# A change to a kernel

A Trainium2 kernel in Tile. Each change is traced through the code before it is run; then its result is given, and at the end why.

## The inputs

From the reference program:

~~~python
D_MODEL = 2048
BATCH = 1
SEQ = 512
DEPTH = 1
CHUNK = 64
HEAD_DIM = 128
N_MIXERS = 4
HEADS_PER_MIXER = D_MODEL // (N_MIXERS * HEAD_DIM)
D_GROUP = HEADS_PER_MIXER * HEAD_DIM
D_MIX = N_MIXERS * D_GROUP
DN_CONV = 4
B_PREV_CHUNKS = 8
REL_CLIP = 256
SWA_WINDOW = 128
C_PREV_CHUNKS = SWA_WINDOW // CHUNK
C_KV_HEADS = HEADS_PER_MIXER // 2
SGU_BLOCK = 128
D_FF = ((8 * D_MODEL // 3 + 127) // 128) * 128
FFN_CONV = 3
EPS = 1e-6
IN_SPLITS = ((D_GROUP,) * 4 + (HEADS_PER_MIXER,) * 2 + (D_GROUP,) * 3
             + (D_GROUP, C_KV_HEADS * HEAD_DIM, C_KV_HEADS * HEAD_DIM) + (D_GROUP, D_GROUP))
N_IN = sum(IN_SPLITS)
kernel_name = 'hybrid_parallel_group_streaming_encoder'
_first_inputs = setup_inputs
_narrow_inputs = setup_inputs
~~~

The reference program's inputs, by name, type and shape:

~~~text
x: float32 [1, 512, 2048]
c: float32 [1, 2048]
ada_w: float32 [1, 2048, 12288]
ada_b: float32 [1, 12288]
mix_pre_g: float32 [1, 2048]
mix_post_g: float32 [1, 2048]
w_in: float32 [1, 2048, 5640]
dn_conv_w: float32 [1, 4, 1536]
dn_a_log: float32 [1, 4]
dn_dt_bias: float32 [1, 4]
dn_norm_g: float32 [1, 128]
rel_bias: float32 [1, 4, 513]
sinks: float32 [1, 4]
sgu_norm_g: float32 [1, 512]
sgu_w: float32 [1, 4, 128, 128]
sgu_b: float32 [1, 4, 128]
w_out: float32 [1, 2048, 2048]
ffn_pre_g: float32 [1, 2048]
ffn_post_g: float32 [1, 2048]
ffn_w_up: float32 [1, 2048, 11008]
ffn_conv_w: float32 [1, 3, 5504]
ffn_conv_b: float32 [1, 5504]
ffn_w_down: float32 [1, 5504, 2048]
~~~

## The kernel

This version passes the check below. Parts that the changes do not touch are left out, as marked.

~~~python
import math
from contextlib import ExitStack
import numpy as np
import concourse.bass as bass
import concourse.tile as tile
from concourse import mybir
from concourse._compat import with_exitstack
F32 = mybir.dt.float32
F32R = mybir.dt.float32r
AF = mybir.ActivationFunctionType
ALU = mybir.AluOpType
AX = mybir.AxisListType
P = 128
T = 512
NTT = T // P
D = 2048
KT = D // P
H = 4
HD = 128
FF = 5504
NFT = FF // P
UW = 1024
EPS = 1e-6
NEG = -1e30
QK = HD ** -0.5
AQ, AK, AV, AG, AB, AA = 0, 512, 1024, 1536, 2048, 2052
BQ, BK, BV, CQ, CK, CV, DU, DV = 2056, 2568, 3080, 3592, 4104, 4360, 4616, 5128
CVW = 264
SHM, SCM, GTM, SHF, SCF, GTF = (i * D for i in range(6))
NG, NP, NB = 5, 4, 10
PLAIN = list(range(2 * NG * NP, NFT))
KSTEPS = [(0, 1), (2, 3), (4, 5), (6, 7), (8, 9, 10, 11), (12, 13, 14, 15)]
def cols(a, n):
    return list(range(a, a + n))
def plan_in():
    out = []
    for s, ks in enumerate(KSTEPS):
        for key, base in (("k", AK), ("q", AQ), ("v", AV), ("g", AG)):
# ... lines 39 to 47 left out
    allk = tuple(range(KT))
    def fm(key, base, n):
        for j in range(0, n, 2):
            us = [(allk[i:i + 4], cols(base + j * P, 256)) for i in range(0, KT, 4)]
            out.append(("FM", [(key, j), (key, j + 1)], allk, None, us))
    def tm(key, base):
        us = [(allk[i:i + 2], cols(base, 512)) for i in range(0, KT, 2)]
        out.append(("TM", key, allk, None, us))
# ... lines 56 to 63 left out
def plan_out():
    order = list(range(8)) + list(range(12, 16)) + list(range(8, 12))
    return [[(tuple(order[i:i + 2]), cols(cb * 512, 512)) for i in range(0, KT, 2)] for cb in range(4)]
def cross(k, c0, c1):
    return [((k,), c0 + c1), ((k + 1,), c1 + c0)]
def plan_up():
    plain = {}
    for pr in (PLAIN[:2], PLAIN[2:]):
        w = len(pr) * P
        nk = UW // w
        plain[pr[0]] = [
            [(tuple(range(i, i + nk)), cols(half * FF + pr[0] * P, w)) for i in range(0, KT, nk)]
            for half in range(2)
        ]
    fast = []
    for p in range(2):
        for n in range(NB):
            for j in range(NP):
                fast += cross(2 * (p * NP + j), cols(n * 512, 512), cols(FF + n * 512, 512))
    return plain, fast
def plan_down():
    fast = []
    for g in range(NG):
        for np_ in range(2):
            c0, c1 = cols(np_ * 1024, 512), cols(np_ * 1024 + 512, 512)
            for j in range(NP):
                fast += cross(2 * (g * NP + j), c0, c1)
    plain = [(tuple(PLAIN[:2]), cols(cb * 512, 512)) for cb in range(4)]
    plain += [(tuple(PLAIN[2:]), cols(h * 1024, 1024)) for h in range(2)]
    return fast, plain
def plan_ada():
    first = [cols(SCM + c * 256, 256) + cols(SHM + c * 256, 256) for c in range(8)]
    gtm = [cols(GTM + c * 512, 512) for c in range(4)]
    ff = [cols(SCF + c * 256, 256) + cols(SHF + c * 256, 256) for c in range(8)]
    gtf = [cols(GTF + c * 512, 512) for c in range(4)]
    return first + gtm + ff + gtf
class Packer:
    def __init__(self):
        self.units = []
    def add(self, unit):
        self.units.append(unit)
        return len(self.units) - 1
    def pack(self, w):
        out = np.zeros((len(self.units), P, UW), w.dtype)
        wv = w.reshape(w.shape[0] // P, P, w.shape[1])
        for i, (ks, cs) in enumerate(self.units):
            c0 = np.asarray(cs)
            blk = wv[list(ks)][:, :, c0]
            out[i, :, :len(ks) * len(cs)] = blk.transpose(1, 0, 2).reshape(P, -1)
        return out
def all_plans():
    pin, pout, pup, pdn, pada = Packer(), Packer(), Packer(), Packer(), Packer()
    gin = [(k, key, ks, s, [(pin.add(u), u) for u in us]) for k, key, ks, s, us in plan_in()]
    gout = [[(pout.add(u), u) for u in us] for us in plan_out()]
    plain, fast = plan_up()
    gup = {f: [[(pup.add(u), u) for u in us] for us in halves] for f, halves in plain.items()}, [pup.add(u) for u in fast]
    fast, plain = plan_down()
    gdn = [(pdn.add(u), u) for u in plain], [pdn.add(u) for u in fast]
    gada = [[(pada.add(((2 * i, 2 * i + 1), cs))) for i in range(8)] for cs in plan_ada()]
    return (pin, gin), (pout, gout), (pup, gup), (pdn, gdn), (pada, gada)
CST = [("ident", P), ("blk", P), ("top", P), ("bot", P), ("triB", P), ("tril", P), ("tri", 64), ("neg", 64), ("strict", 64), ("offd", 64)]
CSTO, _at = {}, 0
# ... lines 126 to 128 left out
NCST = _at
COLP = [("bsc", 16), ("bsh", 16), ("preg", 16), ("bscf", 16), ("bshf", 16), ("fpreg", 16), ("cond", 16),
# ... lines 131 to 135 left out
NCOL = _at
# ... lines 137 to 154 left out
    cst = np.concatenate([d[k] for k, _ in CST], axis=1)
# ... lines 156 to 166 left out
    (pin, _), (pout, _), (pup, _), (pdn, _), (pada, _) = all_plans()
    def col(v):
        v = np.asarray(v).reshape(-1, P)
        return v.T
    ab = i["ada_b"][0]
    cw = i["dn_conv_w"][0]
    fw = i["ffn_conv_w"][0]
# ... lines 174 to 187 left out
    cst, ali, x0 = host_consts()
# ... lines 189 to 200 left out
def trunk_kernel(ctx: ExitStack, tc: tile.TileContext, a: dict, out: bass.AP):
    nc = tc.nc
    (_, gin), (_, gout), (_, gup), (_, gdn), (_, gada) = all_plans()
    def pool(name, bufs, **kw):
        return tc.tile_pool(name=name, bufs=bufs, **kw)
    cp = ctx.enter_context(pool("cp", 1))
    hold = ExitStack()
    hp = hold.enter_context(pool("hp", 1, side="right"))
    wp = ctx.enter_context(pool("wp", NHL))
    sp = ctx.enter_context(pool("sp", 12))
    pp = ctx.enter_context(pool("pp", 4, space=bass.MemoryType.PSUM))
    dp = ctx.enter_context(pool("dp", 1, space=bass.MemoryType.DRAM))
    mixing = ExitStack()
    gp = mixing.enter_context(pool("gp", 1))
    tp = mixing.enter_context(pool("tp", NT_))
    scope = [ExitStack()]
    cur = [scope[0].enter_context(pool("ma", NM))]
    def new_scope(name, n):
        scope[0].close()
        scope[0] = ExitStack()
        cur[0] = scope[0].enter_context(pool(name, n))
    uid = [0]
    def nm(s):
        uid[0] += 1
        return f"{s}{uid[0]}"
    def mt(s="m", shape=(P, 512), dt=F32):
        return cur[0].tile(list(shape), dt, tag="m", name=nm(s))
    def tt_(s="t"):
        return tp.tile([P, 512], F32, tag="t", name=nm(s))
    def st(n, s="s"):
        return sp.tile([P, n], F32, tag=f"s{n}", name=nm(s))
    def acc(s="acc"):
        return pp.tile([P, 512], F32, tag="acc", name=nm(s))
    def mx(s="mx"):
        return pp.tile([P, 512], F32, tag="mx", name=nm(s))
    V, S, G, TE = nc.vector, nc.scalar, nc.gpsimd, nc.tensor
    cst = cp.tile([P, NCST], F32, name="cst")
    cs = {n: cst[:, o:o + w] for n, (o, w) in CSTO.items()}
    ident = cs["ident"]
    colp = cp.tile([P, NCOL], F32, name="colp")
    nc.sync.dma_start(out=colp, in_=a["colp"])
    def cv(n):
        o, w = COLO[n]
        return colp[:, o:o + w]
    ones = cp.tile([P, P], F32, name="ones")
    G.memset(ones, 1.0)
    epst = cp.tile([P, 1], F32, name="epst")
    G.memset(epst, EPS)
    def bc3(ap, n):
        return ap.unsqueeze(2).broadcast_to([ap.shape[0], ap.shape[1], n])
    def rep(ap, n):
        return ap.unsqueeze(1).broadcast_to([ap.shape[0], n, ap.shape[1]])
    def v4(ap):
        return ap.rearrange("p (a b) -> p a b", a=4)
    def v2(ap):
        return ap.rearrange("p (a b) -> p a b", a=2)
    def v8(ap):
        return ap.rearrange("p (a b) -> p a b", a=8)
    def rstd(ss, n, s="r"):
        w = ss.shape[1]
        sd = st(w, s + "d")
        S.activation(sd, ss, AF.Sqrt, bias=epst, scale=1.0 / n)
        r = st(w, s)
        V.reciprocal(r, sd)
        return r, sd
    def wunit(src, nk, w, own=True):
        raw = wraw() if own else araw()
        nc.sync.dma_start(out=raw[:, :nk * w], in_=src[:, :nk * w])
        step = max(1, 512 // w)
        out_ = []
        for j in range(0, nk, step):
            m = min(step, nk - j) * w
            hi = wp.tile([P, 512], F32R, tag="hi", name=nm("hi"))
            lo = wp.tile([P, 512], F32R, tag="lo", name=nm("lo"))
            split(raw[:, j * w:j * w + m], hi[:, :m], lo[:, :m])
            out_ += [(hi[:, i * w:(i + 1) * w], lo[:, i * w:(i + 1) * w]) for i in range(min(step, nk - j))]
        return out_
    def wraw():
        return wp.tile([P, UW], F32, tag="raw", name=nm("raw"), bufs=NRAW)
    def araw():
        return gp.tile([P, UW], F32, tag="ada", name=nm("ada"), bufs=NADA)
    def split(src, hi, lo):
        S.activation(hi, src, AF.Copy)
        V.tensor_tensor(lo, src, hi, ALU.subtract)
    def mm3(o, sh, sl, mh, ml, first, last):
        TE.matmul(o, sh, mh, start=first, stop=False)
        TE.matmul(o, sh, ml, start=False, stop=False)
        TE.matmul(o, sl, mh, start=False, stop=last)
    def hslot(kt, s):
        return (hp.tile([P, 512], F32R, tag=f"hh{kt}", name=nm(s + "h")),
                hp.tile([P, 512], F32R, tag=f"hl{kt}", name=nm(s + "l")))
    cond = cp.tile([P, 16], F32, name="cond")
    tc0 = st(16)
    S.activation(tc0, cv("cond"), AF.Tanh, scale=0.5)
    V.scalar_tensor_tensor(cond, tc0, 1.0, cv("cond"), ALU.add, ALU.mult)
    V.tensor_scalar(cond, cond, 0.5, None, ALU.mult)
    bsc1 = cp.tile([P, 16], F32, name="bsc1")
    V.tensor_scalar(bsc1, cv("bsc"), 1.0, None, ALU.add)
    bscf1 = cp.tile([P, 16], F32, name="bscf1")
    V.tensor_scalar(bscf1, cv("bscf"), 1.0, None, ALU.add)
    mixing_open = [True]
    def galloc(s, dt=F32):
        if mixing_open[0]:
            return gp.tile([P, 512], dt, tag="ga", name=nm(s), bufs=NGA)
        return mt(s, dt=dt)
    def gemv_unit(accs, eng, uidx, i, wide=True):
        if wide:
            raw = araw()
            nc.sync.dma_start(out=raw, in_=a["ada"][uidx])
        for j in range(2):
            c1 = cond[:, 2 * i + j:2 * i + j + 1]
            if wide:
                src = raw[:, j * 512:(j + 1) * 512]
            else:
                src = mt("ada")
                nc.sync.dma_start(out=src, in_=a["ada"][uidx][:, j * 512:(j + 1) * 512])
            if eng not in accs:
                accs[eng] = galloc("ga")
                if eng is V:
                    V.tensor_scalar(accs[eng], src, c1, None, ALU.mult)
                else:
                    S.activation(accs[eng], src, AF.Copy, scale=c1)
            elif eng is V:
                V.scalar_tensor_tensor(accs[eng], src, c1, accs[eng], ALU.mult, ALU.add)
            else:
                S.activation(src, src, AF.Copy, scale=c1)
                G.tensor_tensor(accs[eng], accs[eng], src, ALU.add)
    def join(accs):
        ts = list(accs.values())
        if len(ts) == 2:
            V.tensor_tensor(ts[0], ts[0], ts[1], ALU.add)
        return ts[0]
    def mod_cols(ga, bs1, bsh, g, c):
        ps = mx("gps")
        for j in range(4):
            TE.matmul(ps[:, j:j + 1], ga[:, j * P:(j + 1) * P], ones[:, 0:1], start=True, stop=True)
        ca = cp.tile([P, 2], F32, name=nm("ca"))
        cb = cp.tile([P, 2], F32, name=nm("cb"))
        sl = slice(2 * c, 2 * c + 2)
        V.tensor_tensor(ca, ps[:, 0:2], bs1[:, sl], ALU.add)
        V.tensor_tensor(ca, ca, g[:, sl], ALU.mult)
        V.tensor_tensor(cb, ps[:, 2:4], bsh[:, sl], ALU.add)
        return ca, cb
    xT = []
    for kt in range(KT):
        xT.append(hp.tile([P, 512], F32, tag=f"hl{kt}", name=nm("x")))
        nc.sync.dma_start(out=xT[kt], in_=a["xT"][kt])
    def x_norm():
        ps = mx("xss")
        for kt in range(KT):
            sq = tt_("sq")
            S.activation(sq, xT[kt], AF.Square)
            TE.matmul(ps, ones, sq, start=kt == 0, stop=kt == KT - 1)
        rB = gp.tile([P, 512], F32, name="rB")
        S.activation(rB, ps, AF.Sqrt, bias=epst, scale=1.0 / D)
        V.reciprocal(rB, rB)
        return rB
    rB = x_norm()
    hh, hl = [None] * KT, [None] * KT
    def make_h(kt, ca, cb):
        h_ = gp.tile([P, 512], F32, tag="xn", name=nm("xn"), bufs=NBR)
        G.tensor_tensor(h_, xT[kt], rB, ALU.mult)
        hh[kt] = hp.tile([P, 512], F32R, tag=f"hh{kt}", name=nm("hh"))
        S.activation(hh[kt], h_, AF.Identity, bias=cb, scale=ca)
        S.activation(h_, h_, AF.Identity, bias=cb, scale=ca)
        hl[kt] = hp.tile([P, 512], F32R, tag=f"hl{kt}", name=nm("hl"))
        G.tensor_tensor(hl[kt], h_, hh[kt], ALU.subtract)
    def mod_units(c):
        accs = {}
        for i in range(8):
            yield lambda i=i: gemv_unit(accs, (G, V, G, V, G, V, G, V)[i], gada[c][i], i, c > 0)
        def fin():
            ca, cb = mod_cols(join(accs), bsc1, cv("bsh"), cv("preg"), c)
            for j in range(2):
                make_h(2 * c + j, ca[:, j:j + 1], cb[:, j:j + 1])
        yield fin
    pace = [0, 0.0]
    def between():
        pace[1] += pace[0]
        while pace[1] >= 1:
            pace[1] -= 1
            bg_step()
    def fm_group(g, evict, ws=None):
        _, keys, ks, step, us = g
        n = len(keys)
        if len(us) == 1:
            (ui, (uk, uc)) = us[0]
            if ws is None:
                ws = wunit(a["w_in"][ui], len(uk), len(uc))
            for t in range(n):
                p_ = acc()
                o = slice(t * P, (t + 1) * P)
                for j, kt in enumerate(uk):
                    mm3(p_, ws[j][0][:, o], ws[j][1][:, o], hh[kt], hl[kt], j == 0, j == len(uk) - 1)
                evict(keys[t], p_, step)
            return
        ps = None
        for n_, (ui, (uk, uc)) in enumerate(us):
            ws = wunit(a["w_in"][ui], len(uk), len(uc), n_ % 2 == 0)
            between()
            if ps is None:
                ps = [acc() for t in range(n)]
            for j, kt in enumerate(uk):
                for t in range(n):
                    o = slice(t * P, (t + 1) * P)
                    mm3(ps[t], ws[j][0][:, o], ws[j][1][:, o], hh[kt], hl[kt], kt == ks[0], kt == ks[-1])
        for t in range(n):
            evict(keys[t], ps[t], step)
    def tm_mm(p_, sh, sl, wh, wl, first, last):
        TE.matmul(p_, sh, wh, start=first, stop=False)
        TE.matmul(p_, sh, wl, start=False, stop=False)
        TE.matmul(p_, sl, wh, start=False, stop=last)
    def tm_group(g, evict):
        _, key, ks, step, us = g
        ps = None
        for n_, (ui, (uk, uc)) in enumerate(us):
            w = len(uc)
            ws = wunit(a["w_in"][ui], len(uk), w, n_ % 2 == 0)
            between()
            if ps is None:
                ps = [acc() for _ in range(NTT)]
            order = [(j, tt) for j in range(len(uk)) for tt in range(NTT)]
            if len(us) == 1:
                order = [(j, tt) for tt in range(NTT) for j in range(len(uk))]
            for j, tt in order:
                kt = uk[j]
                sl = slice(tt * P, (tt + 1) * P)
                tm_mm(ps[tt][:, :w], hh[kt][:, sl], hl[kt][:, sl], ws[j][0], ws[j][1], kt == ks[0], kt == ks[-1])
        for tt in range(NTT):
            evict(key, tt, ps[tt], step)
    std = dp.tile([30, P, 512], F32, name="std")
    STG = {"g": 0, "bv": 4, "bk": 8, "dv": 12, "ck": 16, "bq": 18, "cq": 22, "du": 26}
    cvb = gp.tile([P, 4, CVW], F32, name="cvb")
    part = {}
    def ev_early_fm(key, ps, step):
        if step == 0:
            part[key] = mt("pa")
            S.activation(part[key], ps, AF.Copy)
        else:
            V.tensor_tensor(part[key], part[key], ps, ALU.add)
        if key[0] == "g" and step == len(KSTEPS) - 1:
            t = tt_("sg")
            x_ = part.pop(key)
            S.activation(t, x_, AF.Tanh, scale=0.5)
            V.scalar_tensor_tensor(t, t, 1.0, x_, ALU.add, ALU.mult)
            nc.sync.dma_start(out=std[STG["g"] + key[1]], in_=t)
    def ev_early_tm(key, tt, ps, step):
        if step == 0:
            S.activation(cvb[:, tt, :], ps[:, :CVW], AF.Copy)
        else:
            V.tensor_tensor(cvb[:, tt, :], cvb[:, tt, :], ps[:, :CVW], ALU.add)
    early = [g for g in gin if g[3] is not None]
    late = [g for g in gin if g[3] is None]
    first = list(mod_units(0))
    for f in first[:6]:
        f()
    ui, (uk, uc) = early[0][4][0]
    w0 = wunit(a["w_in"][ui], len(uk), len(uc))
    for f in first[6:]:
        f()
    nextc = 1
    for s, ks in enumerate(KSTEPS):
        gs = [g for g in early if g[3] == s]
        fs = []
        upto = (KSTEPS[s + 1][-1] + 1) // 2 if s + 1 < len(KSTEPS) else 8
        while nextc < upto:
            fs += list(mod_units(nextc))
            nextc += 1
        for i, g in enumerate(gs):
            if g[0] == "FM":
                fm_group(g, ev_early_fm, w0 if s == i == 0 else None)
            else:
                tm_group(g, ev_early_tm)
            n = -(-len(fs) // max(1, len(gs) - 2 - i))
            for f in fs[:n]:
                f()
            fs = fs[n:]
    nc.sync.dma_start(out=cst, in_=a["cst"])
    mixd = dp.tile([KT, P, 512], F32, name="mixd")
    sfd = dp.tile([2, D], F32, name="sfd")
    fcol = []
    ones_r = cp.tile([P, P], F32R, name="ones_r")
    S.activation(ones_r, ones, AF.Copy)
    accd = dp.tile([16, P, 512], F32, name="accd")
    def bg_units(cs_):
        for c in cs_:
            accs = {}
            for i in range(8):
                yield lambda c=c, i=i, accs=accs: gemv_unit(accs, (G, V)[i % 2] if c < 20 else V, gada[c][i], i, c < 20)
            yield lambda c=c, accs=accs: nc.sync.dma_start(out=accd[c - 8], in_=join(accs))
    def rtile(s, dt=F32):
        if mixing_open[0]:
            return gp.tile([P, 512], dt, tag="xn", name=nm(s), bufs=NBR)
        return mt(s, dt=dt)
    def bg_row(c):
        ga, gh, gl = rtile("ga"), rtile("gh", F32R), rtile("gl", F32R)
        nc.sync.dma_start(out=ga, in_=accd[c - 8])
        split(ga, gh, gl)
        ps = mx("gtps")
        TE.matmul(ps, ones_r, gh, start=True, stop=False)
        TE.matmul(ps, ones_r, gl, start=False, stop=True)
        return ps
    def gate_row(c, w, o):
        ps = bg_row(c)
        gt, pg = rtile("gt"), rtile("pg")
        sl = slice(o * 512, (o + 1) * 512)
        nc.sync.dma_start(out=gt, in_=a["gtb"][:, w * D + o * 512:w * D + (o + 1) * 512].partition_broadcast(P))
        nc.sync.dma_start(out=pg, in_=a["mpg" if w == 0 else "fpg"][0:1, sl].partition_broadcast(P))
        V.tensor_tensor(gt, gt, ps, ALU.add)
        V.tensor_tensor(gt, gt, pg, ALU.mult)
        return gt
    def ff_row(c):
        ps = bg_row(c)
        row = rtile("row")[0:1, :]
        V.tensor_copy(row, ps[0:1, :])
        o = slice((c - 12) * 256, (c - 11) * 256)
        nc.sync.dma_start(out=sfd[:, o].rearrange("a (o b) -> o a b", o=1), in_=row.rearrange("p (a b) -> p a b", a=2))
    def ff_cols():
        for w, bs in ((0, bscf1), (1, cv("bshf"))):
            f = cp.tile([P, 16], F32, name=nm("fcol"))
            nc.sync.dma_start(out=f, in_=sfd[w:w + 1, :].rearrange("o (k p) -> p (o k)", p=P))
            V.tensor_tensor(f, f, bs, ALU.add)
            if w == 0:
                V.tensor_tensor(f, f, cv("fpreg"), ALU.mult)
            fcol.append(f)
    bg = bg_units(range(8, 20))
    def bg_step(n=1):
        for _ in range(n):
            f = next(bg, None)
            if f is None:
                return
            f()
    tmt = {}
    def ev_late_fm(key, ps, step):
        n_, j = key
        t = tt_("lf")
        if n_ == "du":
            S.activation(t, ps, AF.Gelu_apprx_tanh)
            V.tensor_tensor(t, t, sgo[j], ALU.mult)
            put_mix(12 + j, t)
            return
        S.activation(t, ps, AF.Copy)
        nc.sync.dma_start(out=std[STG[n_] + j], in_=t)
    def ev_late_tm(key, tt, ps, step):
        t = tt_("lt")
        S.activation(t, ps, AF.Gelu_apprx_tanh if key == "dv" else AF.Copy)
        nc.sync.dma_start(out=std[STG[key] + tt], in_=t)
    def late_groups(name, rate):
        pace[0] = rate
        for g in late:
            if (g[1][0][0] if g[0] == "FM" else g[1]) == name:
                if g[0] == "FM":
                    fm_group(g, ev_late_fm)
                else:
                    tm_group(g, ev_late_tm)
    def staged(name, j):
        t = mt("sd")
        nc.sync.dma_start(out=t, in_=std[STG[name] + j])
        return t
    smallt = cp.tile([P, 12], F32, name="smallt")
    S.dma_start(out=smallt, in_=a["small"].partition_broadcast(P))
    def conv_silu2(key, ct):
        x_ = part.pop(key)
        y = mt("cv")
        w = cv("cw")
        V.tensor_scalar(y, x_, w[:, ct * 4 + 3:ct * 4 + 4], None, ALU.mult)
        for i in (2, 1, 0):
            d = 3 - i
            V.scalar_tensor_tensor(y[:, d:], x_[:, :T - d], w[:, ct * 4 + i:ct * 4 + i + 1], y[:, d:], ALU.mult, ALU.add)
        S.activation(x_, y, AF.Tanh, scale=0.5)
        V.scalar_tensor_tensor(y, x_, 1.0, y, ALU.add, ALU.mult)
        return y
    def s16(s):
        return cp.tile([P, 16], F32, name=nm(s))
    def ht(ap):
        return ap.rearrange("p (h t) -> p t h", h=4)
    beta, la, z, e_, pz, s2_ = s16("beta"), s16("la"), st(16, "z"), st(16, "e"), st(16, "pz"), st(16, "s2")
    S.activation(ht(beta), cvb[:, :, 256:260], AF.Tanh, scale=0.5)
    V.tensor_scalar(beta, beta, 0.5, 0.5, ALU.mult, ALU.add)
    V.tensor_tensor(ht(z), cvb[:, :, 260:264], rep(smallt[:, 4:8], 4), ALU.add)
    V.scalar_tensor_tensor(e_, z, -1.0, z, ALU.mult, ALU.max)
    S.activation(e_, e_, AF.Exp, scale=-1.0)
    V.tensor_scalar(pz, e_, 2.0, None, ALU.add)
    V.reciprocal(pz, pz)
    V.tensor_tensor(e_, e_, pz, ALU.mult)
    V.tensor_tensor(s2_, e_, e_, ALU.mult)
    V.tensor_scalar(pz, s2_, 1.0 / 17, 1.0 / 15, ALU.mult, ALU.add)
    for dn in (13, 11, 9, 7, 5, 3, 1):
        V.tensor_tensor(pz, pz, s2_, ALU.mult)
        V.tensor_scalar(pz, pz, 1.0 / dn, None, ALU.add)
    V.tensor_tensor(pz, pz, e_, ALU.mult)
    V.tensor_scalar(z, z, 0.0, None, ALU.max)
    V.scalar_tensor_tensor(la, pz, 2.0, z, ALU.mult, ALU.add)
    nea = st(4)
    S.activation(nea, smallt[:, 0:4], AF.Exp)
    V.tensor_scalar(nea, nea, -1.0, None, ALU.mult)
    V.tensor_tensor(v4(la), v4(la), bc3(nea, 4), ALU.mult)
    gps = mx("g")
    TE.matmul(gps[:, 0:16], cs["triB"], la, start=True, stop=True)
    TE.matmul(gps[:, 16:32], cs["blk"], la, start=True, stop=True)
    TE.matmul(gps[:, 32:48], cs["top"], la, start=True, stop=True)
    TE.matmul(gps[:, 48:64], cs["bot"], la, start=True, stop=True)
    ng_ = s16("ng")
    V.tensor_scalar(ng_, gps[:, 0:16], -1.0, None, ALU.mult)
    kd = s16("kd")
    V.tensor_tensor(kd, gps[:, 16:32], ng_, ALU.add)
    S.activation(kd, kd, AF.Exp)
    V.tensor_tensor(kd, kd, beta, ALU.mult)
    egl = cp.tile([P, 2, 16], F32, name="egl")
    S.activation(egl.rearrange("p a b -> p (a b)"), gps[:, 32:64], AF.Exp)
    kq = [[mt("kq").rearrange("p (m s c) -> p m s c", m=2, s=4) for _ in range(2)] for _ in range(H)]
    for key, base, c_, sl in (("k", 4, 0.5, slice(1, 3)), ("q", 0, 0.5 * QK, slice(0, 4, 3))):
        ebias = cp.tile([P, 1], F32, name=nm("ebias"))
        G.memset(ebias, EPS / (c_ * c_))
        for h in range(H):
            y = conv_silu2((key, h), base + h)
            sq = mt("sq")
            S.activation(sq, y, AF.Square)
            ssp = mx("ss")
            for tt in range(NTT):
                TE.matmul(ssp[:, tt:tt + 1], sq[:, tt * P:(tt + 1) * P], ones[:, 0:1], start=True, stop=True)
            nr = st(4, "nr")
            S.activation(nr, ssp[:, 0:4], AF.Sqrt, bias=ebias, scale=0.25 / (c_ * c_))
            V.reciprocal(nr, nr)
            G.tensor_tensor(v4(sq), rep(ident, 4), bc3(nr, P), ALU.mult)
            ps = mx("nB")
            TE.matmul(ps, ones, sq, start=True, stop=True)
            for m in range(2):
                i0 = y[:, m * 256:(m + 1) * 256].rearrange("p (m s c) -> p m s c", m=2, s=2)
                i1 = ps[:, m * 256:(m + 1) * 256].rearrange("p (m s c) -> p m s c", m=2, s=2)
                V.tensor_tensor(kq[h][m][:, :, sl, :], i0, i1, ALU.mult)
    def kqc(h, n, q):
        return kq[h][n // 4][:, (n // 2) % 2, ((1, 2), (0, 3))[q][n % 2], :]
    kpr = []
    for tt in range(NTT):
        ps = mx("kT")
# ... lines 637 to 644 left out
    for tt in range(NTT):
        ps = mx("vT")
        for h in range(H):
            TE.transpose(ps[:, h * P:(h + 1) * P], vT[h][:, tt * P:(tt + 1) * P], ident)
        t = mt("vt")
        S.activation(t, ps, AF.Copy, scale=0.5)
        vtm.append(t)
    attn, ktl = [], []
    kdc = mt("kdc").rearrange("p (g c) -> p g c", g=16)
    for hp_ in range(2):
        g8 = slice(8 * hp_, 8 * hp_ + 8)
        tl = mt("tl")
        V.tensor_tensor(v8(tl), rep(cs["tri"], 8), bc3(la[:, g8], 64), ALU.mult)
        gb = mx("gB")
        TE.matmul(gb, cs["blk"], tl, start=True, stop=True)
        dec = tl
        V.tensor_tensor(v8(dec), v8(gb), rep(cs["neg"], 8), ALU.add)
        V.tensor_tensor(v8(dec), v8(dec), bc3(ng_[:, g8], 64), ALU.add)
        S.activation(dec, dec, AF.Exp)
        V.tensor_tensor(v8(dec), v8(dec), bc3(beta[:, g8], 64), ALU.mult)
        prod = []
        for q in (1, 0):
            ps = mx("kk")
            for g in range(8):
                h, tt = 2 * hp_ + g // 4, g % 4
                for e in range(2):
                    TE.matmul(ps[64 * e:64 * e + 64, g * 64:(g + 1) * 64], kqc(h, 2 * tt + e, 0), kqc(h, 2 * tt + e, q),
                              start=True, stop=True)
            prod.append(ps)
        at = mt("at")
        V.tensor_tensor(at, prod[0], dec, ALU.mult)
        attn.append(at)
        V.tensor_tensor(v8(dec), v8(dec), rep(cs["strict"], 8), ALU.mult)
        kk = mt("kk")
        V.tensor_tensor(kk, prod[1], dec, ALU.mult)
        for b in range(4):
            r = slice(32 * b, 32 * b + 32)
            c = slice((b % 2) * 32, (b % 2) * 32 + 32)
            G.tensor_copy(kdc[r, g8, :], v8(kk)[r, :, c])
        V.tensor_tensor(v8(kk), v8(kk), rep(cs["offd"], 8), ALU.mult)
        ktl.append(kk)
    kdd = dp.tile([P, 16, 32], F32, name="kdd")
    S.dma_start(out=kdd, in_=kdc)
    for h in range(H):
        tl = mt("tg")
        V.tensor_tensor(v4(tl), rep(cs["triB"], 4), bc3(la[:, 4 * h:4 * h + 4], P), ALU.mult)
        gb = mx("gF")
        TE.matmul(gb, ones, tl, start=True, stop=True)
        S.activation(tl, gb, AF.Exp)
        for m in range(2):
            i1 = tl[:, m * 256:(m + 1) * 256].rearrange("p (m s c) -> p m s c", m=2, s=2)
            for sl in (slice(0, 4, 3), slice(1, 3)):
                V.tensor_tensor(kq[h][m][:, :, sl, :], kq[h][m][:, :, sl, :], i1, ALU.mult)
    kts = [mt("kts").rearrange("p (s c) -> p s c", s=16) for _ in range(2)]
    kv_ = kdd.rearrange("(b s) g c -> b g s c", b=4)
    for half in range(2):
        for b in range(4):
            p0 = half * 64 + b * 16
            for m in range(2):
                eng = S if half == 0 else nc.sync
                eng.dma_start(out=kts[m][p0:p0 + 16], in_=kv_[b, :, m * 16:(m + 1) * 16, :])
    x0t = mt("x0")
    nc.sync.dma_start(out=x0t, in_=a["x0"])
    xv = x0t.rearrange("p (i c) -> p i c", i=32)
    tmp = mt("tmpi").rearrange("p (i c) -> p i c", i=32)
    for j in range(31):
        n = 31 - j
        V.tensor_tensor(tmp[:, :n, :], bc3(kts[j // 16][:, j % 16, j + 1:32], 16),
                        xv[:, j:j + 1, :].broadcast_to([P, n, 16]), ALU.mult)
        V.tensor_tensor(xv[:, j + 1:, :], xv[:, j + 1:, :], tmp[:, :n, :], ALU.subtract)
    xtr = mt("xtr")
    xtv = xtr.rearrange("p (c i) -> p c i", c=16)
    V.tensor_copy(xtv, x0t.rearrange("p (i c) -> p c i", i=32))
    md = dp.tile([P, 16, 32], F32, name="md")
    mtd = dp.tile([P, 16, 32], F32, name="mtd")
    mdv = md.rearrange("(b i) g c -> b g i c", b=4)
    mtv = mtd.rearrange("(b c) g i -> b g c i", b=4)
    for half in range(2):
# ... lines 723 to 728 left out
    S.dma_start(out=mc.rearrange("p (g c) -> p g c", g=16), in_=md)
# ... lines 730 to 733 left out
        for src, dst in ((mc, mbd), (mtc, mtb)):
# ... lines 735 to 752 left out
    ngc = cp.tile([P, 1], F32, name="ngc")
# ... lines 754 to 757 left out
        tt, e = n // 2, n % 2
        ro = slice(64 * e, 64 * e + 64)
        ko = slice(64 - 64 * e, 128 - 64 * e)
        def gsl(h):
            o = ((h % 2) * 4 + tt) * 64
            return slice(o, o + 64)
# ... lines 764 to 816 left out
    def put_mix(kt, t):
        nc.sync.dma_start(out=mixd[kt], in_=t)
    def softmax_norm(p_, w, den):
        rs = st(1)
        V.reciprocal(rs, den)
        V.tensor_scalar(p_[:, :w], p_[:, :w], rs, None, ALU.mult)
# ... lines 823 to 829 left out
    mv = cp.tile([P, 4, 2], F32, name="mv")
    for tt in range(NTT):
# ... lines 832 to 836 left out
    vr, _ = rstd(mv[:, :, 1], 1, "vr")
    for tt in range(NTT):
# ... lines 839 to 841 left out
    for g in range(4):
        ps = mx("sg")
        for tt in range(NTT):
            TE.matmul(ps[:, tt * P:(tt + 1) * P], tmt[("dv", tt)][:, g * P:(g + 1) * P], sgw[:, g * P:(g + 1) * P],
                      start=True, stop=True)
        t = cur[0].tile([P, 512], F32, tag="sgo", name=nm("sgo"), bufs=4)
# ... lines 848 to 850 left out
    for tt in range(NTT):
# ... lines 852 to 878 left out
        ps = mx("pv")
# ... lines 880 to 929 left out
        ps = mx("cv")
# ... lines 931 to 941 left out
    korder = [kt for _, (uk, _) in gout[0] for kt in uk]
    def load_mix(uk):
        raw = wraw()
        nc.sync.dma_start(out=raw.rearrange("p (k t) -> p k t", k=2), in_=mixd[uk[0]:uk[0] + 2].rearrange("k p t -> p k t"))
        for j, kt in enumerate(uk):
            mh[kt], ml[kt] = hslot(kt, "m")
            split(raw[:, j * 512:(j + 1) * 512], mh[kt], ml[kt])
    sy = cp.tile([P, 4, 16], F32, name="sy")
    ygd = dp.tile([NTT, 4, P, 512], F32, name="ygd")
    ygT = []
    def turn(ygs):
        for j in range(4):
            ps = mx("hT")
            for tt in range(NTT):
                TE.transpose(ps[:, tt * P:(tt + 1) * P], ygs[tt][:, j * P:(j + 1) * P], ident)
            t = mt("ygT")
            S.activation(t, ps, AF.Copy)
            ygT.append(t)
    def x_sums(cb):
        xs = []
        for tt in range(NTT):
            if tt % 2 == 0:
                xw = araw()
            xr = xw[:, tt % 2 * 512:(tt % 2 + 1) * 512]
            nc.sync.dma_start(out=xr, in_=a["x"][tt * P:(tt + 1) * P, cb * 512:(cb + 1) * 512])
            jk = galloc("jx")
            S.activation(jk, xr, AF.Square, accum_out=sy[:, 3, tt * 4 + cb:tt * 4 + cb + 1])
            xs.append(xr)
        return xs
    prev = None
    gts = [gate_row(8, 0, 0)]
    for cb in range(4):
        gt = gts.pop(0)
        ps = None
        us = gout[cb]
        ws = {}
        for n_, (ui, (uk, uc)) in enumerate(us):
# ... lines 979 to 999 left out
        for tt in range(NTT):
# ... lines 1001 to 1017 left out
    s3 = cp.tile([P, 16], F32, name="s3")
    V.reduce_sum(s3, sy.rearrange("p a (b c) -> p (a b) c", b=4), AX.X)
    r1 = cp.tile([P, 4], F32, name="r1")
# ... lines 1021 to 1026 left out
    r2, _ = rstd(s1, D, "r2")
    r12 = cp.tile([P, 4], F32, name="r12")
    def to_h2(kt, src, t):
        sc_, bi = fcol[0][:, kt:kt + 1], fcol[1][:, kt:kt + 1]
        hh[kt], hl[kt] = hslot(kt, "f")
        S.activation(hh[kt], src, AF.Identity, bias=bi, scale=sc_)
        S.activation(t, src, AF.Identity, bias=bi, scale=sc_)
        V.tensor_tensor(hl[kt], t, hh[kt], ALU.subtract)
        if kt % 2:
            p, j = divmod(kt // 2, NP)
            put_blocks(xw[0], h2d[p, :, :, j, :])
    h2d = dp.tile([2, 8, P, NP, 256], F32, name="h2d")
    actd = dp.tile([NG, 8, P, NP, 256], F32, name="actd")
    def put_blocks(q, dst):
        nc.sync.dma_start(out=dst[0:4].rearrange("i p c -> p i c"), in_=v4(q))
    def put_sums(q, s_, dst, eng):
        q, s_ = v4(q), v4(s_)
        eng.tensor_tensor(s_[:, 3, :], q[:, 1, :], q[:, 3, :], ALU.add)
        eng.tensor_tensor(s_[:, 1, :], q[:, 0, :], q[:, 1, :], ALU.subtract)
        eng.tensor_tensor(s_[:, 0, :], s_[:, 3, :], q[:, 0, :], ALU.subtract)
        eng.tensor_tensor(s_[:, 2, :], q[:, 2, :], s_[:, 0, :], ALU.subtract)
        return lambda: nc.sync.dma_start(out=dst[4:8].rearrange("i p c -> p i c"), in_=s_)
    rB2, xw = [], [None]
    def diag(r_, eng):
        dg = mt("dg")
        eng.tensor_tensor(v4(dg), rep(ident, 4), bc3(r_, P), ALU.mult)
        return dg
    def make_row(dg):
        ps = mx("rB")
        TE.matmul(ps, ones, dg, start=True, stop=True)
        t = mt("rB")
        S.activation(t, ps, AF.Copy)
        rB2.append(t)
# ... lines 1060 to 1062 left out
    for tt in range(NTT):
# ... lines 1064 to 1078 left out
        ps = mx("hT")
        j = kt - 12
        for tt in range(NTT):
# ... lines 1082 to 1091 left out
    pld = dp.tile([len(PLAIN), P, 512], F32, name="pld")
    def switch():
        scope[0].close()
        mixing.close()
        mixing_open[0] = False
        ap_[0] = ctx.enter_context(pool("ap", 1))
        scope[0] = ExitStack()
        cur[0] = scope[0].enter_context(pool("mf", NF))
    def glu(f, pa, pg, y):
        cw, cb_ = cv("fcw"), cv("fcb")
        t = mt("fa")
        S.activation(t, pa, AF.Copy, scale=cw[:, 3 * f + 2:3 * f + 3])
        V.scalar_tensor_tensor(t[:, 1:], pa[:, :T - 1], cw[:, 3 * f + 1:3 * f + 2], t[:, 1:], ALU.mult, ALU.add)
        V.scalar_tensor_tensor(t[:, 2:], pa[:, :T - 2], cw[:, 3 * f:3 * f + 1], t[:, 2:], ALU.mult, ALU.add)
        S.activation(t, t, AF.Gelu_apprx_tanh, bias=cb_[:, f:f + 1])
        V.tensor_tensor(y, t, pg, ALU.mult)
    def up_plain(pr, first=False):
        n = len(pr)
        w = n * P
        ps = [None, None]
# ... lines 1112 to 1133 left out
    STEPS = (("X", True, 0, "B11", 0, 0), ("Z", True, 2, "B21", 0, 0), ("X", False, 4, "T2", 0, 1),
# ... lines 1135 to 1138 left out
    def a_tile(src, i, load=True):
        h_, l_ = (ap_[0].tile([P, 1024], F32R, tag=f"{x}{i}", name=nm("a" + x)) for x in "hl")
        if load:
            if dn[0] is None:
                raw = cur[0].tile([P, 1024], F32, tag="ar", name=nm("ar"), bufs=4)
            else:
                raw = dn[0].tile([P, 1024], F32, tag="ar", name=nm("ar"), bufs=2)
            nc.sync.dma_start(out=raw, in_=src[STEPS[i][2]].rearrange("p j c -> p (j c)"))
            S.activation(h_, raw, AF.Copy)
            (V, G)[i % 2].tensor_tensor(l_, raw, h_, ALU.subtract)
        return h_, l_
    def draw():
        n = nraw[0] % (NRAW + NRAW1 + NRAW2)
        nraw[0] += 1
        if NRAW1 <= n < NRAW + NRAW1:
            return wraw()
        if n < NRAW1:
            return ap_[0].tile([P, UW], F32, tag="raw1", name=nm("raw"), bufs=NRAW1)
        return dn[0].tile([P, UW], F32, tag="raw2", name=nm("raw"), bufs=NRAW2)
    def t2(dt=F32):
        return dn[0].tile([P, 512], dt, tag="t2", name=nm("t2"), bufs=NP + 1)
    def dsplit(src, eng):
        if nsp[0] < 2 * NP or nsp[0] % (NHL + NHL2) < NHL:
            h_, l_ = (wp.tile([P, 512], F32R, tag=x, name=nm(x)) for x in ("hi", "lo"))
        else:
            h_, l_ = (dn[0].tile([P, 512], F32R, tag=x, name=nm(x), bufs=NHL2) for x in ("hi", "lo"))
        nsp[0] += 1
        S.activation(h_, src, AF.Copy)
        eng.tensor_tensor(l_, src, h_, ALU.subtract)
        return h_, l_
    def fast_block(A, src, units, bank, evict, after, slow=()):
        b = []
        for j in range(NP):
# ... lines 1172 to 1178 left out
        for i, (ch, fresh, _, key, half, co) in enumerate(STEPS):
# ... lines 1180 to 1205 left out
    def add_to(c, tt, co, ps, new):
        if c[tt][co] is None:
            c[tt][co] = new()
            S.activation(c[tt][co], ps, AF.Copy)
        else:
            V.tensor_tensor(c[tt][co], c[tt][co], ps, ALU.add)
    LAST = {(0, 0): 1, (1, 1): 4, (0, 1): 5, (1, 0): 6}
    up_plain(PLAIN[:2], True)
    def late_sums(p, j, new):
        q = new()
        nc.sync.dma_start(out=v4(q), in_=h2d[p, 0:4, :, j, :].rearrange("i p c -> p i c"))
        return lambda eng: put_sums(q, q, h2d[p, :, :, j, :], eng)
    def qtile():
        return cur[0].tile([P, 1024], F32, tag="q", name=nm("q"), bufs=NQ)
    for j in range(NP):
        late_sums(0, j, lambda: ap_[0].tile([P, 1024], F32, tag="raw1", name=nm("q"), bufs=NRAW1))(V)()
    up_plain(PLAIN[2:])
    A = [a_tile(h2d[0], i) for i in range(NA0)]
# ... lines 1224 to 1229 left out
    partd = dp.tile([NB, NTT, 2, P, 512], F32, name="partd")
    x1d = dp.tile([NTT, 2, P, 1024], F32, name="x1d")
    gtd = dp.tile([4, 512], F32, name="gtd")
    bg = bg_units(range(20, 24))
    def ctile():
        return cpl.tile([P, 512], F32, tag="c", name=nm("c"))
# ... lines 1236 to 1251 left out
            def after(i, p=p, n=n, c=c):
                if not p:
                    for (half, co), k in LAST.items():
                        if k == i:
                            for tt in (2 * half, 2 * half + 1):
                                nc.sync.dma_start(out=partd[n, tt, co], in_=c[tt][co])
                if not p and not n and NA0 + i < 7:
                    A.append(a_tile(h2d[0], NA0 + i))
                if n == NB - 1:
                    A[i] = a_tile((h2d[1], actd[0])[p], i)
# ... lines 1262 to 1293 left out
    def ytile():
        ny[0] += 1
        return ctile() if ny[0] <= NC else ds.tile([P, 512], F32, tag="y", name=nm("y"), bufs=16 - NC)
    for g in range(NG):
        for np_ in range(2):
            def after(i, g=g, np_=np_):
                if np_ == 1 and g + 1 < NG:
                    A[i] = a_tile(actd[g + 1], i)
# ... lines 1302 to 1304 left out
    wide = [a_tile(None, i, False) for i in range(7)]
# ... lines 1306 to 1313 left out
    for ui, (uk, uc) in gdn[0]:
        raw = wraw()
        nc.sync.dma_start(out=raw, in_=a["w_dn"][ui])
        for j in range(2):
            f, cb = (uk[j], uc[0] // 512) if len(uk) == 2 else (uk[0], uc[0] // 512 + j)
            ws[(f, cb)] = slots[len(ws)]
            split(raw[:, j * 512:(j + 1) * 512], *ws[(f, cb)])
    gts = []
    for c in (0, 2):
        t = draw()
        nc.sync.dma_start(out=t, in_=gtd[c:c + 2, :].rearrange("c n -> (c n)").partition_broadcast(P))
        gts.append(t)
    for tt in range(NTT):
        sl = slice(tt * P, (tt + 1) * P)
        sq = st(4)
        x1 = []
        for h in range(2):
            t = draw()
            nc.sync.dma_start(out=t, in_=x1d[tt, h])
            x1.append(t)
        for cb in range(4):
            ps = mx("dl")
# ... lines 1336 to 1340 left out
            V.tensor_tensor(y, y, ps, ALU.add)
            S.activation(t2(), y, AF.Square, accum_out=sq[:, cb:cb + 1])
            G.tensor_tensor(y, y, gts[cb // 2][:, cb % 2 * 512:(cb % 2 + 1) * 512], ALU.mult)
        ss = st(1)
        V.reduce_sum(ss, sq, AX.X)
        r, _ = rstd(ss, D, "rf")
        for cb in range(4):
            y = ya[tt][cb]
            V.scalar_tensor_tensor(y, y, r, x1[cb // 2][:, cb % 2 * 512:(cb % 2 + 1) * 512], ALU.mult, ALU.add)
            nc.sync.dma_start(out=out[sl, cb * 512:(cb + 1) * 512], in_=y)
NM = 25
NMB = 21
NT_ = 4
NF = 6
NRAW = 4
NHL = 4
NRAW1 = 4
NRAW2 = 4
NC = 10
NQ = 3
NU = 4
SLOW = ()
NHL2 = 4
NADA = 5
RATE = (.5, .5, 1, 2, 3, 3, 3)
NGA = 4
NBR = 4
NA0 = 3
def kernel(**inputs):
    import concourse.bacc as bacc
    from concourse.bass_utils import run_bass_kernel_spmd
    arrays = host_pack(inputs)
    nc = bacc.Bacc("TRN2", target_bir_lowering=False, num_devices=1)
    aps = {}
    for n, v in arrays.items():
        aps[n] = nc.dram_tensor(n, v.shape, mybir.dt.from_np(v.dtype), kind="ExternalInput").ap()
    o = nc.dram_tensor("out", (T, D), F32, kind="ExternalOutput").ap()
    with tile.TileContext(nc) as tc:
        trunk_kernel(tc, aps, o)
    r = run_bass_kernel_spmd(nc, [arrays], core_ids=[0])
    return r.results[0]["out"].reshape(1, T, D)
~~~

## The check

Each version is built for the chip and then run in the instruction-level simulator with its race detector on. The run must end, and the outputs must be finite and agree with the reference within bounds. A version can fail by a data race, a semaphore race, a deadlock, NaN or inf, wrong values, a read of memory that it has not written, or a refusal by the build. The simulator fills memory that was never written with NaN and refuses most reads of bytes that still belong to an earlier tile. Tile gives a tile its slot at its first write; tiles of one tag take their slots in the order in which the code first writes them, while other ready work may be reordered; a deadlock over slots is found when the kernel is built.

## Change 1, to the kernel above

~~~diff
--- before.py
+++ after.py
@@ -93,6 +93,7 @@
     return fast, plain
 def plan_ada():
     first = [cols(SCM + c * 256, 256) + cols(SHM + c * 256, 256) for c in range(8)]
+    first[0] = [i for kt in range(2) for base in (SCM, SHM) for i in cols(base + kt * P, P)]
     gtm = [cols(GTM + c * 512, 512) for c in range(4)]
     ff = [cols(SCF + c * 256, 256) + cols(SHF + c * 256, 256) for c in range(8)]
     gtf = [cols(GTF + c * 512, 512) for c in range(4)]
@@ -239,6 +240,7 @@
     ident = cs["ident"]
     colp = cp.tile([P, NCOL], F32, name="colp")
     nc.sync.dma_start(out=colp, in_=a["colp"])
+    nc.sync.dma_start(out=ident, in_=a["cst"][:, 0:P])
     def cv(n):
         o, w = COLO[n]
         return colp[:, o:o + w]
@@ -279,9 +281,9 @@
         return wp.tile([P, UW], F32, tag="raw", name=nm("raw"), bufs=NRAW)
     def araw():
         return gp.tile([P, UW], F32, tag="ada", name=nm("ada"), bufs=NADA)
-    def split(src, hi, lo):
+    def split(src, hi, lo, eng=None):
         S.activation(hi, src, AF.Copy)
-        V.tensor_tensor(lo, src, hi, ALU.subtract)
+        (eng or V).tensor_tensor(lo, src, hi, ALU.subtract)
     def mm3(o, sh, sl, mh, ml, first, last):
         TE.matmul(o, sh, mh, start=first, stop=False)
         TE.matmul(o, sh, ml, start=False, stop=False)
@@ -289,6 +291,11 @@
     def hslot(kt, s):
         return (hp.tile([P, 512], F32R, tag=f"hh{kt}", name=nm(s + "h")),
                 hp.tile([P, 512], F32R, tag=f"hl{kt}", name=nm(s + "l")))
+    smallt = cp.tile([P, 12], F32, name="smallt")
+    S.dma_start(out=smallt, in_=a["small"].partition_broadcast(P))
+    nea = cp.tile([P, 4], F32, name="nea")
+    S.activation(nea, smallt[:, 0:4], AF.Exp)
+    V.tensor_scalar(nea, nea, -1.0, None, ALU.mult)
     cond = cp.tile([P, 16], F32, name="cond")
     tc0 = st(16)
     S.activation(tc0, cv("cond"), AF.Tanh, scale=0.5)
@@ -303,19 +310,23 @@
         if mixing_open[0]:
             return gp.tile([P, 512], dt, tag="ga", name=nm(s), bufs=NGA)
         return mt(s, dt=dt)
-    def gemv_unit(accs, eng, uidx, i, wide=True):
+    def gemv_unit(accs, eng, uidx, i, wide=True, half=None):
+        w = 512 if half is None else 256
         if wide:
             raw = araw()
             nc.sync.dma_start(out=raw, in_=a["ada"][uidx])
+        elif half is not None:
+            raw = mt("ada")
+            nc.sync.dma_start(out=v2(raw), in_=v2(a["ada"][uidx])[:, :, half * 256:(half + 1) * 256])
         for j in range(2):
             c1 = cond[:, 2 * i + j:2 * i + j + 1]
-            if wide:
-                src = raw[:, j * 512:(j + 1) * 512]
+            if wide or half is not None:
+                src = raw[:, j * w:(j + 1) * w]
             else:
                 src = mt("ada")
                 nc.sync.dma_start(out=src, in_=a["ada"][uidx][:, j * 512:(j + 1) * 512])
             if eng not in accs:
-                accs[eng] = galloc("ga")
+                accs[eng] = galloc("ga")[:, :w]
                 if eng is V:
                     V.tensor_scalar(accs[eng], src, c1, None, ALU.mult)
                 else:
@@ -346,29 +357,59 @@
         xT.append(hp.tile([P, 512], F32, tag=f"hl{kt}", name=nm("x")))
         nc.sync.dma_start(out=xT[kt], in_=a["xT"][kt])
     def x_norm():
+        ss = gp.tile([P, 512], F32, name="rB")
+        s2 = galloc("ss")
+        warm = st(1)
+        S.activation(warm, tc0[:, 0:1], AF.Square)
+        S.activation(warm, warm, AF.Sqrt)
+        for kt in range(KT):
+            a_ = (ss, s2)[kt % 2]
+            sq = tt_("sq") if kt > 1 else a_
+            S.activation(sq, xT[kt], AF.Square)
+            if kt > 1:
+                V.tensor_tensor(a_, a_, sq, ALU.add)
+        V.tensor_tensor(ss, ss, s2, ALU.add)
         ps = mx("xss")
-        for kt in range(KT):
-            sq = tt_("sq")
-            S.activation(sq, xT[kt], AF.Square)
-            TE.matmul(ps, ones, sq, start=kt == 0, stop=kt == KT - 1)
-        rB = gp.tile([P, 512], F32, name="rB")
-        S.activation(rB, ps, AF.Sqrt, bias=epst, scale=1.0 / D)
-        V.reciprocal(rB, rB)
-        return rB
+        for tt in range(NTT):
+            TE.matmul(ps[:, tt:tt + 1], ss[:, tt * P:(tt + 1) * P], ones[:, 0:1], start=True, stop=True)
+        r, _ = rstd(ps[:, 0:NTT], D, "rx")
+        V.tensor_tensor(v4(ss), rep(ident, 4), bc3(r, P), ALU.mult)
+        ps = mx("xrB")
+        TE.matmul(ps, ones, ss, start=True, stop=True)
+        S.activation(ss, ps, AF.Copy)
+        return ss
     rB = x_norm()
     hh, hl = [None] * KT, [None] * KT
-    def make_h(kt, ca, cb):
-        h_ = gp.tile([P, 512], F32, tag="xn", name=nm("xn"), bufs=NBR)
-        G.tensor_tensor(h_, xT[kt], rB, ALU.mult)
+    def make_h(kt, ca, cb, h_=None):
+        if h_ is None:
+            h_ = xn(kt)
         hh[kt] = hp.tile([P, 512], F32R, tag=f"hh{kt}", name=nm("hh"))
         S.activation(hh[kt], h_, AF.Identity, bias=cb, scale=ca)
         S.activation(h_, h_, AF.Identity, bias=cb, scale=ca)
         hl[kt] = hp.tile([P, 512], F32R, tag=f"hl{kt}", name=nm("hl"))
-        G.tensor_tensor(hl[kt], h_, hh[kt], ALU.subtract)
+        (G if kt else V).tensor_tensor(hl[kt], h_, hh[kt], ALU.subtract)
+    def xn(kt):
+        h_ = gp.tile([P, 512], F32, tag="xn", name=nm("xn"), bufs=NBR)
+        (G if kt else V).tensor_tensor(h_, xT[kt], rB, ALU.mult)
+        return h_
+    def first_half(kt):
+        accs = {}
+        for i in range(8):
+            gemv_unit(accs, (G if i in HV else V), gada[0][i], i, False, kt)
+        h_ = xn(kt)
+        ga = join(accs)
+        ps = mx("gps")
+        for j in range(2):
+            TE.matmul(ps[:, j:j + 1], ga[:, j * P:(j + 1) * P], ones[:, 0:1], start=True, stop=True)
+        ca, cb = (cp.tile([P, 1], F32, name=nm("ca")) for _ in range(2))
+        sl = slice(kt, kt + 1)
+        V.scalar_tensor_tensor(ca, ps[:, 0:1], bsc1[:, sl], cv("preg")[:, sl], ALU.add, ALU.mult)
+        V.tensor_tensor(cb, ps[:, 1:2], cv("bsh")[:, sl], ALU.add)
+        make_h(kt, ca, cb, h_)
     def mod_units(c):
         accs = {}
         for i in range(8):
-            yield lambda i=i: gemv_unit(accs, (G, V, G, V, G, V, G, V)[i], gada[c][i], i, c > 0)
+            yield lambda i=i: gemv_unit(accs, (G, V, G, V, G, V, G, V)[i], gada[c][i], i)
         def fin():
             ca, cb = mod_cols(join(accs), bsc1, cv("bsh"), cv("preg"), c)
             for j in range(2):
@@ -451,13 +492,37 @@
             V.tensor_tensor(cvb[:, tt, :], cvb[:, tt, :], ps[:, :CVW], ALU.add)
     early = [g for g in gin if g[3] is not None]
     late = [g for g in gin if g[3] is None]
-    first = list(mod_units(0))
-    for f in first[:6]:
-        f()
-    ui, (uk, uc) = early[0][4][0]
-    w0 = wunit(a["w_in"][ui], len(uk), len(uc))
-    for f in first[6:]:
-        f()
+    g0, g1 = early[:2]
+    first_half(0)
+    tiles, fw = [], []
+    for g in (g0, g1):
+        fw.append(wraw())
+    fws = [[None] * 2 for _ in range(2)]
+    WE = (V, V)
+    def first_w(i, j):
+        ui = (g0, g1)[i][4][0][0]
+        o = slice(j * 512, (j + 1) * 512)
+        nc.sync.dma_start(out=fw[i][:, o], in_=a["w_in"][ui][:, o])
+        fws[i][j] = tuple(wp.tile([P, 512], F32R, tag=x, name=nm(x)) for x in ("hi", "lo"))
+        split(fw[i][:, o], *fws[i][j], WE[j])
+    for i in range(2):
+        first_w(i, 0)
+    tiles = [(0, t, acc()) for t in range(4)] + [(1, t, mx("acc")) for t in range(3)]
+    def first_mm(i, t, ps, js):
+        o = slice(t * P, (t + 1) * P)
+        for j in js:
+            mm3(ps, fws[i][j][0][:, o], fws[i][j][1][:, o], hh[j], hl[j], j == 0, j == 1)
+    for i, t, ps in tiles:
+        first_mm(i, t, ps, (0,))
+    first_half(1)
+    for i in range(2):
+        first_w(i, 1)
+    for i, t, ps in tiles:
+        first_mm(i, t, ps, (1,))
+        ev_early_fm((g0, g1)[i][1][t], ps, 0)
+    ps = acc()
+    first_mm(1, 3, ps, (0, 1))
+    ev_early_fm(g1[1][3], ps, 0)
     nextc = 1
     for s, ks in enumerate(KSTEPS):
         gs = [g for g in early if g[3] == s]
@@ -467,15 +532,17 @@
             fs += list(mod_units(nextc))
             nextc += 1
         for i, g in enumerate(gs):
-            if g[0] == "FM":
-                fm_group(g, ev_early_fm, w0 if s == i == 0 else None)
+            if s == 0 and i < 2:
+                pass
+            elif g[0] == "FM":
+                fm_group(g, ev_early_fm)
             else:
                 tm_group(g, ev_early_tm)
-            n = -(-len(fs) // max(1, len(gs) - 2 - i))
+            n = -(-len(fs) // max(1, len(gs) - 2 - i)) if s else FS0[i]
             for f in fs[:n]:
                 f()
             fs = fs[n:]
-    nc.sync.dma_start(out=cst, in_=a["cst"])
+    nc.sync.dma_start(out=cst[:, P:], in_=a["cst"][:, P:])
     mixd = dp.tile([KT, P, 512], F32, name="mixd")
     sfd = dp.tile([2, D], F32, name="sfd")
     fcol = []
@@ -557,8 +624,6 @@
         t = mt("sd")
         nc.sync.dma_start(out=t, in_=std[STG[name] + j])
         return t
-    smallt = cp.tile([P, 12], F32, name="smallt")
-    S.dma_start(out=smallt, in_=a["small"].partition_broadcast(P))
     def conv_silu2(key, ct):
         x_ = part.pop(key)
         y = mt("cv")
@@ -591,9 +656,6 @@
     V.tensor_tensor(pz, pz, e_, ALU.mult)
     V.tensor_scalar(z, z, 0.0, None, ALU.max)
     V.scalar_tensor_tensor(la, pz, 2.0, z, ALU.mult, ALU.add)
-    nea = st(4)
-    S.activation(nea, smallt[:, 0:4], AF.Exp)
-    V.tensor_scalar(nea, nea, -1.0, None, ALU.mult)
     V.tensor_tensor(v4(la), v4(la), bc3(nea, 4), ALU.mult)
     gps = mx("g")
     TE.matmul(gps[:, 0:16], cs["triB"], la, start=True, stop=True)
@@ -680,7 +742,7 @@
         for b in range(4):
             r = slice(32 * b, 32 * b + 32)
             c = slice((b % 2) * 32, (b % 2) * 32 + 32)
-            G.tensor_copy(kdc[r, g8, :], v8(kk)[r, :, c])
+            V.tensor_copy(kdc[r, g8, :], v8(kk)[r, :, c])
         V.tensor_tensor(v8(kk), v8(kk), rep(cs["offd"], 8), ALU.mult)
         ktl.append(kk)
     kdd = dp.tile([P, 16, 32], F32, name="kdd")
@@ -1348,23 +1410,25 @@
             y = ya[tt][cb]
             V.scalar_tensor_tensor(y, y, r, x1[cb // 2][:, cb % 2 * 512:(cb % 2 + 1) * 512], ALU.mult, ALU.add)
             nc.sync.dma_start(out=out[sl, cb * 512:(cb + 1) * 512], in_=y)
-NM = 25
-NMB = 21
-NT_ = 4
-NF = 6
+NM = 24
+NMB = 20
+NT_ = 3
+NF = 4
 NRAW = 4
-NHL = 4
+NHL = 5
 NRAW1 = 4
 NRAW2 = 4
 NC = 10
 NQ = 3
 NU = 4
 SLOW = ()
-NHL2 = 4
+NHL2 = 3
 NADA = 5
-RATE = (.5, .5, 1, 2, 3, 3, 3)
-NGA = 4
-NBR = 4
+RATE = (1, 1, 2, 2, 3, 3, 3)
+NGA = 3
+NBR = 5
+HV = (1, 4)
+FS0 = (0, 3, 3, 3, 3)
 NA0 = 3
 def kernel(**inputs):
     import concourse.bacc as bacc
~~~

### Trace

1. Hunks in order.
- `plan_ada`: `first[0]` columns reordered to scale/shift per kt.
- Early DMA of `ident` = `cst[:, 0:P]`; the later DMA covers `cst[:, P:]` only.
- `split` gains `eng`.
- `smallt` and `nea` move to the top; `nea` now sits in `cp`.
- `gemv_unit` gains `half`: 256-wide units from tag `m`, accumulators `ga[:, :256]`.
- `x_norm` rewritten: `ss` (name `rB`), `s2` (tag `ga`), `warm` (tag `s1`), two `mx` tiles.
- `make_h`, `xn`, `first_half`: tags `xn`, `hh`, `hl`, `mx`, `cp`.
- `mod_units` is always wide.
- New prologue: 2 `raw`, 4 `hi`/`lo` pairs, 5 `acc`, 3 `mx`.
- Step 0 skips groups 0 and 1; pacing by `FS0`.
- `kdc` copy moves from G to V.
- Constants: NM 24, NMB 20, NT_ 3, NF 4, NHL 5, NHL2 3, NGA 3, NBR 5, RATE.

2. Column order. `first[0]` is SCM 0:128, SHM 0:128, SCM 128:256, SHM 128:256. A unit holds k = 2i in columns 0:512 and k = 2i+1 in 512:1024. `v2(a["ada"][uidx])[:, :, half*256:(half+1)*256]` takes, for both k, [scale kt, shift kt] with kt = half. It lands in `v2(raw)` as (2, 256). `src = raw[:, j*256:(j+1)*256]` pairs with `cond[:, 2*i+j]`. In `first_half`, `ps[:, 0:1]` is the scale and `ps[:, 1:2]` the shift. `ca = (ps0 + bsc1) * preg` and `cb = ps1 + bsh` match `mod_cols`. With `nextc = 1`, `mod_units(0)` is never called, so the reordered columns reach only `first_half`.

3. Who writes `ident` before the new read in `x_norm`? `CST` begins with `("ident", P)`, so it spans columns 0:128. `nc.sync.dma_start(out=ident, in_=a["cst"][:, 0:P])` precedes `rep(ident, 4)`. The other `cs[...]` entries are first read after the `cst[:, P:]` DMA. The lines that set the offsets are left out.

4. `x_norm` by hand. kt=0 squares into `ss` and kt=1 into `s2`. kt=2 adds a `t` tile into `ss`, kt=7 into `s2`, kt=15 into `s2`. Each `sq` is read once, so 3 slots cycle. After `ss += s2`, matmul tt contracts the partitions of `ss[:, tt*128:...]` against `ones[:, 0:1]`. That gives the sum over 2048 features of token tt·128+p in `ps[p, tt]`. The Trainium skill, "PSUM — Partial Sum Buffer", states that a first matmul clears written-bits and not data, so the four columns stay readable. `rstd` uses n = D. The diagonal `ident[p,c]*r[p,a]` followed by `ones` gives r of token a·128+c on every partition. `ss` is overwritten only after its readers, which Tile tracks. The result equals the old `rB`.

5. `warm`. `tc0 = tanh(0.5·cond)` is written earlier. Squaring makes it non-negative before Sqrt, so no NaN arises. `tc0` is released after this read, and tag `s16` has 12 slots.

6. Tag `ga` with 3 slots. `s2` is released inside `x_norm`. `first_half` takes the V accumulator at i=0 and the G accumulator at i=1; both free after `join` and the two matmuls. `mod_units` also holds two at once. The second accumulator of the next block needs the previous `fin`, which stands earlier in the code. `x_sums` uses `jk` as a write-only tile.

7. PSUM slots in the prologue; `pp` has 4 per tag. `mx` order of first write: xss, xrB, gps(0), three `mx("acc")`, gps(1). The three stay live until `ev_early_fm` after j=1, which needs `hh[1]`, which needs gps(1). Is a fourth slot free? xss, xrB and gps(0) are all released before `hh[0]` exists, so 3 held plus gps(1) makes exactly 4. For `acc`, four are held, and the fifth, `ps = acc()`, waits for the evict of (0,0), which does not depend on it. No cycle forms.

8. Accumulation flags. Each tile has its own bank. `mm3(..., j == 0, j == 1)` starts at j=0 and stops at j=1, with gps(1) in another bank between them. The final `first_mm(1, 3, ps, (0, 1))` runs both. All eight keys of g0 and g1 are evicted with step 0 into `part`.

9. Weights. `hi`/`lo` hold four live pairs, (0,0), (1,0), (0,1), (1,1), against NHL = 5; pair (1,0) lives until the last `first_mm`. `fw` holds two of 4 `raw` slots. Each half is DMA-written in `first_w(i, j)` before `split` reads it. The layout assumes 2 k × 512 columns: `KSTEPS[0] = (0, 1)` and the printed keys k, q with 512-wide groups agree. The unit construction in `plan_in` is left out.

10. The `hl` tag has one slot and is shared with `xT`. `hl[kt]` needs `xT[kt]` released; its readers are the Square and `xn(kt)`, both before `make_h`. Closed for kt=0 and kt=1 alike.

11. Pacing at s=0. `upto = (3+1)//2 = 2`, so `fs` is `mod_units(1)`, 8 units plus `fin` = 9. Groups are k, q, v, g and the token-major group that `ev_early_tm` serves. `FS0` releases 0, 3, 3, 3, so all 9 have run by i=3 and `hh[2]`, `hh[3]` exist before s=1. `FS0` has five entries, which fits five groups; the exact count lies in the omitted lines of `plan_in`.

12. Tag `m` at 24. Early: 16 `part` tiles plus the `ada` tiles. In the printed mixer, the k pass holds 16 parts less those popped, 8 `kq` (written progressively), `y` and `sq`. After four k heads: 12 parts + 8 `kq`, plus 2 transient is 22. In the q pass it falls. `vtm`, `kpr`, `attn`, `ktl`, `kdc`, `kts` continue in partly omitted lines, so the later peak cannot be formed.

13. Space per partition. Growth: `hi`+`lo` +4 KiB, `xn` +2. Savings while mixing: `m` −2, `t` −2, `ga` −2, net 0 apart from a few small `cp` tiles. After `switch`: +4 from NHL, −4 from NF, −4 from NHL2. NHL+NHL2 stays 8, so the `dsplit` cycle keeps its length. How NF = 4 and NMB = 20 are consumed lies in `up_plain` and other omitted lines. The printed `glu` takes one `mt` per call.

14. Operand legality. New V ops take one PSUM input each (`ps[:, 0:1]`, `ps[:, 1:2]`), with SBUF for the rest. G touches only SBUF. `V.tensor_copy(kdc[r, g8, :], v8(kk)[r, :, c])` has one input, on the same partitions as its output, starting at 0, 32, 64 or 96. It precedes the `offd` multiply that overwrites `kk`. `V.tensor_tensor(hl[0], h_, hh[0])` has the form of `split`.

15. `nea` in `cp` persists to its read in `bc3(nea, 4)`. `smallt` is loaded before its readers. The removed blocks carry no manual waits.

16. Weighing. No printed line yields a race, an unwritten read or a wrong value. The riskiest new access is gps(1) taking an `mx` slot while three accumulators are open; `pool("pp", 4, ...)` closes it with exactly one spare. The remaining risks are a slot deadlock from the smaller NM, NMB, NF or NT_ in omitted code, and after that SBUF space. The forecast is a pass.

Verdict before the run: it passes the check (chance of passing: 70 in 100).

### Result

The version passed the check.

## Why change 1 passed

A near version read memory that it had not written, or went out of bounds:

~~~text
RuntimeError: Attempt to read data for sbuf tensor cst_81 (id: 6) accessed memory that's uninitialized
~~~

From that version to this one:

~~~diff
--- before.py
+++ after.py
@@ -241,4 +241,5 @@
     colp = cp.tile([P, NCOL], F32, name="colp")
     nc.sync.dma_start(out=colp, in_=a["colp"])
+    nc.sync.dma_start(out=ident, in_=a["cst"][:, 0:P])
     def cv(n):
         o, w = COLO[n]
@@ -542,5 +543,5 @@
                 f()
             fs = fs[n:]
-    nc.sync.dma_start(out=cst, in_=a["cst"])
+    nc.sync.dma_start(out=cst[:, P:], in_=a["cst"][:, P:])
     mixd = dp.tile([KT, P, 512], F32, name="mixd")
     sfd = dp.tile([2, D], F32, name="sfd")
~~~

The easiest place to break is the new read of `ident` in `x_norm`: `V.tensor_tensor(v4(ss), rep(ident, 4), bc3(r, P), ALU.mult)`. `ident` is a slice of `cst`. The original kernel loads `cst` only after the early loop, and there `x_norm` used `ones` and never `ident`, so the late load did no harm.

The rule comes from the code and the check. Tile orders a read only after writes traced before it, and the check can fail a version for a read of memory that it has not written. The change adds `nc.sync.dma_start(out=ident, in_=a["cst"][:, 0:P])` ahead of `x_norm` and narrows the late load to `cst[:, P:]`. `("ident", P)` is first in `CST`, so the two DMAs cover columns 0:128 and the rest, without overlap.

The near version kept only the late `nc.sync.dma_start(out=cst, in_=a["cst"])`, and its run stopped with "sbuf tensor cst_81 (id: 6) accessed memory that's uninitialized". The message names the tensor and not the instruction. The reader is that multiply: the code from the creation of `cst` to the late load is printed in full and holds no other read of `cst`. On a chip, not run, stale bytes there would likely corrupt `rB` and every `hh` and `hl` made from it.

A second tight spot holds by count: three `mx("acc")` tiles and the second `gps` tile fill the 4 `mx` slots exactly.

The trace in hindsight. Step 12 miscounts tag `m`: `ev_early_fm` pops the four `g` parts at the last K step, so the k pass starts with 12 parts, and after four k heads 8 parts, 8 `kq` and 2 transient tiles make 18, not 22. The error overstated the load and did not change the verdict. Step 3 decided it: it asked who writes `ident` before the new read in `x_norm` and found the early DMA, the line the near version lacked. Its offset rested on left-out lines. Step 16 ranked the `mx` slot count as the riskiest access; the count of 3 plus 1 in 4 is right, but the near version failed at `ident`. Steps 9, 11, 12 and 13 also rested on left-out lines. The pass settles those doubts for the build and the simulator: the unit layout, the length of `FS0`, slot deadlock under NM 24, NMB 20, NF 4 and NT_ 3, and SBUF space.

To carry over. When a change adds an earlier reader of a constant tile that the kernel loads late, find the DMA that writes those exact columns and confirm that it stands before the new read in the code. If the load is split, check that the pieces cover the whole tile.
